# A change to a kernel

A Trainium2 kernel in raw Bass. Each change is traced through the code before it is run; then its result is given, and at the end why.

## The inputs

From the reference program:

~~~python
D_MODEL = 1024
BATCH = 1
SEQ = 1024
DEPTH = 2
DEC_BATCH = 8
DEC_SEQ = 1
PAST_LEN = 2048
PAGE_SIZE = 128
N_AB = (DEPTH + 1) // 2
N_C = DEPTH // 2
D_A = D_MODEL // 2
DK_A = 128
H_A = D_A // DK_A
DV_A = D_A // H_A
CHUNK_A = 64
D_B = D_MODEL // 2
HD_B = 64
H_B = D_B // HD_B
N_KV_B = 2
REP_B = H_B // N_KV_B
CMP_BLOCK = 32
CMP_STRIDE = 16
CMP_HIDDEN = 2 * HD_B
SEL_BLOCK = 64
N_SEL = 16
N_LOCAL = 2
WINDOW = 512
WIN_BLOCK = 128
QB_SEL = 64
D_C = D_MODEL
CHUNK_C = 128
G_C = 8
GC_DIM = D_C // G_C
D_FF = 4 * D_MODEL
A_COLS = 4 * D_A
KV_COLS = 2 * N_KV_B * HD_B
B_COLS = D_B + 3 * KV_COLS + 3 * H_B
AB_COLS = A_COLS + B_COLS
ATT_SCALE = HD_B ** -0.5
EPS = 1e-6
BIG = 1e6
kernel_name = "hgrn2_nsa_gmlp_hybrid_step"
_drawn_inputs = setup_inputs
def setup_inputs(seed: int = 0) -> dict:
    key = jax.random.key(seed)
    ks = jax.random.split(key, 32)
    nrm = lambda k, shape, scale: jax.random.normal(k, shape, jnp.float32) * scale
    n_pages = PAST_LEN // PAGE_SIZE
    n_pool = (DEC_BATCH * n_pages * 5) // 4
    w_buf = min(WINDOW, PAST_LEN)
    page_table = jax.random.permutation(ks[0], n_pool)[:DEC_BATCH * n_pages].reshape(DEC_BATCH, n_pages).astype(jnp.int32)
    return {
        "x_prompt": nrm(ks[1], (BATCH, SEQ, D_MODEL), 1.0),
        "x_sample": nrm(ks[2], (DEC_BATCH, DEC_SEQ, D_MODEL), 1.0),
        "cache_cmp_kv": nrm(ks[3], (N_AB, n_pool, PAGE_SIZE, 2, N_KV_B, HD_B), 1.0),
        "cache_sel_kv": nrm(ks[4], (N_AB, n_pool, PAGE_SIZE, 2, N_KV_B, HD_B), 1.0),
        "state_win_kv": nrm(ks[5], (N_AB, DEC_BATCH, w_buf, 2, N_KV_B, HD_B), 1.0),
        "state_hgrn": nrm(ks[6], (N_AB, DEC_BATCH, H_A, DK_A, DV_A), 0.5),
        "page_table": page_table,
        "norm_mix": 1.0 + nrm(ks[7], (DEPTH, D_MODEL), 0.1),
        "norm_ffn": 1.0 + nrm(ks[8], (DEPTH, D_MODEL), 0.1),
        "norm_final": 1.0 + nrm(ks[9], (D_MODEL,), 0.1),
        "w_in_ab": nrm(ks[10], (N_AB, D_MODEL, AB_COLS), D_MODEL ** -0.5),
        "w_out_ab": nrm(ks[11], (N_AB, D_A + D_B, D_MODEL), (D_A + D_B) ** -0.5),
        "hgrn_lower_bounds": nrm(ks[12], (N_AB, D_A), 0.5),
        "hgrn_norm": 1.0 + nrm(ks[13], (N_AB, DV_A), 0.1),
        "cmp_pe": nrm(ks[14], (N_AB, 2, CMP_BLOCK, HD_B), 0.1),
        "cmp_w1": nrm(ks[15], (N_AB, 2, CMP_BLOCK * HD_B, CMP_HIDDEN), (CMP_BLOCK * HD_B) ** -0.5),
        "cmp_w2": nrm(ks[16], (N_AB, 2, CMP_HIDDEN, HD_B), CMP_HIDDEN ** -0.5),
        "w_in_c": nrm(ks[17], (N_C, D_MODEL, 2 * D_C), D_MODEL ** -0.5),
        "ln_c_g": 1.0 + nrm(ks[18], (N_C, D_C), 0.1),
        "ln_c_b": nrm(ks[19], (N_C, D_C), 0.1),
        "w_s": nrm(ks[20], (N_C, G_C, CHUNK_C, CHUNK_C), CHUNK_C ** -0.5),
        "b_s": 1.0 + nrm(ks[21], (N_C, G_C, CHUNK_C), 0.1),
        "w_out_c": nrm(ks[22], (N_C, D_C, D_MODEL), D_C ** -0.5),
        "w_ffn1": nrm(ks[23], (DEPTH, D_MODEL, D_FF), D_MODEL ** -0.5),
        "w_ffn2": nrm(ks[24], (DEPTH, D_FF, D_MODEL), D_FF ** -0.5),
    }
def setup_inputs(seed=0):
    import zlib
    import numpy as np
    out = dict(_drawn_inputs(seed))
    spreads = {}
    factors = {}
    for name, (base, spread) in spreads.items():
        noise = np.random.default_rng([zlib.crc32(name.encode()), seed]).standard_normal(out[name].shape)
        drawn = base * np.exp(spread * noise) if base else spread * noise
        out[name] = __import__('jax').numpy.asarray(drawn.astype(out[name].dtype))
    for name, factor in factors.items():
        out[name] = (out[name] * factor).astype(out[name].dtype)
    return out
~~~

## The kernel

This version passes the check below. Parts that the changes do not touch are left out, as marked.

~~~python
from contextlib import ExitStack
import concourse.bass as bass
from concourse import mybir
F32 = mybir.dt.float32
F32R = mybir.dt.float32r
BF16 = mybir.dt.bfloat16
I32 = mybir.dt.int32
U8 = mybir.dt.uint8
ALU = mybir.AluOpType
ACT = mybir.ActivationFunctionType
AX = mybir.AxisListType
P = 128
D = 1024
SEQ = 1024
NB = 8
T = SEQ + NB
TC = T // 3
KT = D // P
NT = SEQ // P
NH = 4
# ... lines 21 to 28 left out
UNIT = 1024
def build(nc, x_prompt, x_sample, cache_cmp, cache_sel, state_win, state_hgrn, page_table,
# ... lines 31 to 35 left out
    with ctx:
        A = KT * T * 4
        base = (nc.sbuf_base + 31) // 32 * 32
        R_H = base
        R_X = R_H + A
        R_W = R_X + 2 * A
        R_G = R_W + 2 * 4 * UNIT + 4 * 8 * UNIT
        R_C = R_G + 2 * A
        def at(name, off, shape, dt=F32):
            return nc.alloc_sbuf_tensor_at(name, shape, dt, offset=off)
        cpos = [R_C]
        def const(name, shape, dt=F32):
            n = 1
            for s in shape[1:]:
                n *= s
            n *= {F32: 4, I32: 4, BF16: 2, U8: 1}[dt]
            t = nc.alloc_sbuf_tensor_at(name, shape, dt, offset=cpos[0])
            cpos[0] += (n + 31) // 32 * 32
            assert cpos[0] <= nc.sbuf_usable_end
            return t
        def sem(name):
            return ctx.enter_context(nc.semaphore(name))
        psum = ctx.enter_context(nc.psum_tensor("psum", [P, 8, 512], F32))
# ... lines 59 to 62 left out
        ident = const("ident", [P, P])
        ones = const("ones", [P, P])
        identb = const("identb", [P, P], BF16)
        causal_neg = const("causal_neg", [P, P], BF16)
        window_neg = const("window_neg", [P, P], BF16)
        small = const("small", [P, 5 * KT + 1 + NH])
        gains = small[:, 0:5 * KT].rearrange("p (n k) -> p n k", n=5)
        hgain = small[:, 5 * KT:5 * KT + 1]
        lbound = const("lbound", [P, 2, NH])
        epsc = const("epsc", [P, 1])
# ... lines 73 to 78 stand in the diff
        wraw = at("wraw", R_W, [P, 2, UNIT])
        whl = at("whl", R_W + 8 * UNIT, [P, 4, 2, UNIT], F32R)
# ... lines 81 to 102 left out
        part_hi = [at(f"part_hi{x}", off, [P, 2, HT], F32R) for x, off in enumerate(OPERANDS)]
        part_lo = [at(f"part_lo{x}", off + 2 * 4 * HT, [P, 2, HT], F32R) for x, off in enumerate(OPERANDS)]
        part_raw = [at(f"part_raw{x}", off + 2 * 4 * HT, [P, 2, HT]) for x, off in enumerate(OPERANDS)]
# ... lines 106 to 116 left out
        wsT = at("wsT", R_H + 12288, [P, 8, P])
        bsb = at("bsb", R_H + 16384, [P, 8, P])
# ... lines 119 to 124 stand in the diff
        ytok = at("ytok", R_X + A, [P, NT, D])
        ytok_s = at("ytok_s", R_W, [NB, D])
# ... lines 127 to 129 left out
        s_x = [sem(f"tokens_landed_or_hidden_spilled{part}") for part in range(3)]
        s_xT = sem("token_transposes")
        s_h0 = sem("residual_started")
        w_landed = [sem("w_landed0"), sem("w_landed1")]
        w_hi = sem("w_hi")
# ... lines 135 to 140 stand in the diff
        n_std = sem("norm_std")
        n_r = sem("norm_rstd")
        n_b = sem("norm_rstd_spread")
        n_R = sem("norm_rstd_ready")
        n_hi = sem("norm_hi")
        n_lo = sem("norm_lo")
# ... lines 147 to 149 left out
        s_spill = sem("spilled")
# ... lines 151 to 155 left out
        def link(eng, ins):
            s, k = (dve_c, "dve") if eng == "dve" else (act_c, "act")
            chain[k] += 1
            ins.then_inc(s, 1)
            return s, chain[k]
        stores = [0]
        def store(eng, dst, src):
            stores[0] += 16
            eng.dma_start(dst, src).then_inc(s_out, 16)
        phases = {}
# ... lines 166 to 168 left out
            nunits[0] += n
        for name, n in (("ab_t", 16), ("ab_n", 10), ("ab_out", 8), ("ffn0", 2), ("c_v", 8), ("c_u", 8), ("c_out", 8), ("ffn1", 2)):
# ... lines 171 to 181 stand in the diff
            for x in range(4):
                sp.dma_start(hT[:, 2 * x:2 * x + 2, :].rearrange("p k t -> p (k t)"),
                             h_spill[:, 2 * x * T:(2 * x + 2) * T]).then_inc(s_reload[x], 16)
        def sp_ffn(sp, layer, first):
            w1 = w_ffn1[layer].rearrange("(k p) n -> p k n", p=P)
            w2 = w_ffn2[layer].rearrange("(k p) n -> p k n", p=P)
            def fast_unit(u):
                if u <= 2:
                    if u == 1:
                        sp.wait_ge(w_ready, first + 2)
                    else:
                        sp.wait_ge(unit_done, first - 1)
# ... lines 194 to 197 left out
            def tiles_made(u, m):
                if u == 0:
                    sp.wait_ge(sA, act_at(layer, f"q{m}"))
                elif m == 0:
# ... lines 202 to 255 left out
            sp.dma_start(m_spill, hT[:, :, :].rearrange("p k t -> p (k t)")).then_inc(s_spill, 16)
# ... lines 257 to 366 left out
        def pool_split(pool, first, count):
            def unit(u, o):
                s, r = u % 4, u % 2
                pool.wait_ge(w_landed[r], o * 8 + 16 * (u // 2 + 1))
                if u >= 4:
                    pool.wait_ge(unit_done, o + (u - 3))
                raw = wraw[:, r, :]
# ... lines 374 to 385 left out
                    for j in range(4):
                        unit(start + j, i * 4)
# ... lines 388 to 393 stand in the diff
                    pe.wait_ge(tiles[0], tiles[1] + (k + 1))
                for n, (wh, ah) in enumerate(PASSES):
# ... lines 396 to 407 left out
        def bank_thirds(bank):
            return psum[:, bank, 0:TC]
        def bank_halves(bank):
            return psum[:, bank, 0:TC].rearrange("p (h t) -> p h t", h=2)
        def t_product_pair(pe, slot, rhs, inc, tiles, inside, freed=None, passes=PASSES, halves=False):
            cut, bank_of = (by_halves, bank_halves) if halves else (by_thirds, bank_thirds)
            steps = [(k, b) for k in range(KT) for b in range(2)]
            if freed:
                steps[1], steps[2] = steps[2], steps[1]
            for k, b in steps:
# ... lines 418 to 423 left out
                if freed and k == 0:
                    pe.wait_ge(freed[0], freed[1] + b)
                for n, (wh, ah) in enumerate(passes):
# ... lines 427 to 432 left out
        def n_product(pe, slot, bank, tile, inc, n_inc):
            lo, m = tile * P, (P if tile < NT else NB)
            for k in range(KT):
                for n, (wh, ah) in enumerate(PASSES):
                    w = whl[:, slot:slot + 2, wh, k * P:(k + 1) * P]
                    last = pe.matmul(psum[0:m, bank, 0:256].rearrange("m (a b) -> m a b", a=2),
# ... lines 439 to 444 stand in the diff
                    inside()
                pe.wait_ge(tiles[0], tiles[1] + (k + 1))
                if k == 0:
                    pe.wait_ge(f_h, 7 + t0 // 3 + F0)
                for t in range(t0, t1):
                    for n, (wh, ah) in enumerate(PASSES):
                        last = pe.matmul(psum[:, t, 0:256].rearrange("m (a b) -> m a b", a=2),
                                         (xhi, xlo)[ah][:, k, t * P:(t + 1) * P],
# ... lines 453 to 456 left out
        def act_high(act, n, h_wait, x_free, k0=0, k1=KT):
            for k in range(k0, k1):
                h_wait(act, k)
                if k == 0 and x_free:
                    act.wait_ge(unit_done, x_free)
                act.activation(xhi[:, k, :], hT[:, k, :], ACT.Copy, scale=gains[:, n, k:k + 1]).then_inc(n_hi, 1)
        def act_high_behind(act, n, h_wait, last_unit):
            for k in range(KT):
# ... lines 465 to 467 left out
                else:
                    act.wait_ge(unit_done, last_unit)
                act.activation(xhi[:, k, :], hT[:, k, :], ACT.Copy, scale=gains[:, n, k:k + 1]).then_inc(n_hi, 1)
        def dve_low(dve, n, k):
            dve.wait_ge(n_hi, 8 * n + k + 1)
            dve.scalar_tensor_tensor(xlo[:, k, :], hT[:, k, :], gains[:, n, k:k + 1], xhi[:, k, :].bitcast(F32),
                                     ALU.mult, ALU.subtract).then_inc(n_lo, 1)
# ... lines 475 to 505 left out
        def act_std(act, n):
            act.wait_ge(n_sum, n)
            act.activation(rstd[:, 1, 0:NT], psum[:, 7, 0:NT], ACT.Sqrt, bias=epsc[:, 0:1], scale=1.0 / D).then_inc(n_std, 1)
            act.activation(rstd[0:NB, 1, NT:NT + 1], psum[0:NB, 7, NT:NT + 1], ACT.Sqrt, bias=epsc[0:NB, 0:1],
                           scale=1.0 / D).then_inc(n_std, 1)
        STDS = {0: 2, 2: 4, 4: 6}
        def dve_rstd(dve, n):
            dve.wait_ge(n_std, STDS[n])
            link("dve", dve.reciprocal(rstd[:, 2, 0:NT], rstd[:, 1, 0:NT]))
            dve.reciprocal(rstd[0:NB, 2, NT:NT + 1], rstd[0:NB, 1, NT:NT + 1]).then_inc(n_r, 1)
        n_ss = sem("norm_sums_broadcast")
        n_ms = sem("norm_mean_squares")
        def pe_square_sums_sample(pe, layer):
            pe.wait_ge(n_acc, 7 * (2 * layer + 1))
            pe.matmul(psum[:, 6, 0:NB], ones[:, :], acc_mlp[:, SEQ:T], start=True, stop=True).then_inc(n_ss, 1)
# ... lines 521 to 525 left out
        def dve_factor_sample(dve, layer, dst):
            dve.wait_ge(n_ss, layer + 1)
            dve.tensor_scalar(dst[:, SEQ:T], psum[:, 6, 0:NB], 1.0 / D, EPS, ALU.mult, ALU.add).then_inc(n_ms, 1)
# ... lines 529 to 542 left out
        def act_spread(act, i, dst):
            act.wait_ge(n_b, 2 * i + 1)
            act.activation(dst[:, 0:SEQ].rearrange("p (a t) -> p a t", a=2), psum[:, 6:8, :], ACT.Copy).then_inc(n_R0, 1)
            act.wait_ge(n_b, 2 * i + 2)
            act.activation(dst[:, SEQ:T], psum[:, 6, 0:NB], ACT.Copy).then_inc(n_R, 1)
        n_R0 = sem("norm_rstd_prompt_ready")
        def act_first(act):
# ... lines 550 to 561 left out
            for k, until in enumerate((1, 1, 4, 8, 12, 17, 17, 17)):
# ... lines 563 to 568 left out
                if k == KT - 2:
# ... lines 570 to 572 left out
                    act.activation(rstd[0:NB, 1, NT:NT + 1], rstd[0:NB, 0, NT:NT + 1], ACT.Sqrt, bias=epsc[0:NB, 0:1],
                                   scale=1.0 / D).then_inc(n_std, 1)
# ... lines 575 to 712 left out
        def pe_ffn(pe, layer, first):
# ... lines 714 to 717 left out
            for u in range(1, 16):
                for i in range(7):
                    pair = banks_of(u)[i]
# ... lines 721 to 752 left out
                    for k in range(4):
                        for n, (wh, ah) in enumerate(PASSES):
                            for h in range(2):
                                last = pe.matmul(psum[:, 2 * pair + h, 0:QT], fast_weights(first, u, i, wh)[:, k, :],
                                                 fast_operand(i, ah)[:, k, h * QT:(h + 1) * QT],
                                                 start=(k == 0 and n == 0 and not joins), stop=(k == 3 and n == 2),
                                                 skip_group_check=joins)
# ... lines 760 to 801 left out
        def act_ffn(act, layer, first, behind=None):
            gain = gains[:, 2 * layer + 1, :]
            def high(u, i):
# ... lines 805 to 812 left out
                else:
                    act.wait_ge(v_pool, pool_at(layer, f"{u}." + ("s1", "s2", "s4", "s3")[i - 3]))
                if n < 6:
                    act.wait_ge(unit_done, first + n // 2)
# ... lines 817 to 822 left out
            def first_relu(m):
                act.wait_ge(unit_done, first + 2)
# ... lines 825 to 829 left out
            def rows_free(u):
                if u <= 2:
                    act.wait_ge(s_spill, 16 * (5 + 2 * layer))
# ... lines 833 to 860 left out
            for k in range(4):
                act.activation(ssum[:, S_T1, k, :], hT[:, k, 0:HT], ACT.Copy, scale=gain[:, k:k + 1]).then_inc(sA, 1)
# ... lines 863 to 868 left out
            for k in range(4):
                act.activation(ssum[:, S_T3, k, :], hT[:, k, HT:T], ACT.Copy, scale=gain[:, k:k + 1]).then_inc(sA, 1)
# ... lines 871 to 925 left out
        def last_tile(dve):
            dve.wait_ge(v_pool, pool_at(1, "with_residual"))
            for c in range(3):
                cols = slice(c * TC, (c + 1) * TC)
# ... lines 930 to 933 left out
        def dve_ffn(dve, layer, first, behind=None):
# ... lines 935 to 967 left out
            def rows_free(u):
                if u <= 2:
                    dve.wait_ge(s_spill, 16 * (5 + 2 * layer))
# ... lines 971 to 1055 left out
                dve.tensor_tensor(thirds(hT[:, n, :]), thirds(hT[:, n, :]), pset(n % 2), ALU.add).then_inc(f_h, 1)
                if behind and 1 <= n < 6:
                    behind(n - 1)
# ... lines 1059 to 1069 stand in the diff
        c_us = sem("gmlp_u_scaled")
        c_u = sem("gmlp_u_gelu")
        c_mix = sem("gmlp_mixed")
# ... lines 1073 to 1077 left out
        def sp_gmlp(sp):
            sp.wait_ge(n_lo, 8 * 2 + 8)
            sp.wait_ge(n_sq, 8 * 2)
            sp.dma_start(h_spill, hT[:, :, :].rearrange("p k t -> p (k t)")).then_inc(s_spill, 16)
            sp.wait_ge(s_spill, 16 * 6)
# ... lines 1083 to 1096 left out
        def pool_gmlp_low(pool):
            for g in range(8):
                pool.wait_ge(c_hi, g + 1)
                pool.tensor_tensor(xlo[:, g, :], uT[:, g, :], xhi[:, g, :].bitcast(F32), ALU.subtract)\
                    .then_inc(c_lo, 1)
        def pe_gmlp(pe):
            for pair in range(4):
                u = phases["c_v"] + 2 * pair
                pe.wait_ge(w_ready, u + 2)
                if pair == 0:
# ... lines 1107 to 1120 stand in the diff
                    pe.wait_ge(c_tril, 1)
                    for g in range(8):
# ... lines 1123 to 1125 left out
                u = phases["c_u"] + k
                pe.wait_ge(w_ready, u + 1)
                if k < 2:
                    pe.wait_ge(c_v, 36)
                else:
                    pe.wait_ge(c_us, k - 1)
                t_product(pe, u % 4, k % 2, (xhi, xlo), 0, KT, P, 0, unit_done)
            pe.wait_ge(c_vn, 9)
            pe.wait_ge(c_mw, 9)
            for g in range(8):
# ... lines 1136 to 1143 left out
                pe.matmul(psum[:, s + 2, 0:NB], vCs[:, g * P:(g + 1) * P], i8w[:, g, :],
                          start=True, stop=True).then_inc(c_mix, 1)
            for n in range(KT):
# ... lines 1147 to 1152 left out
                t_product(pe, u % 4, n % 2, (xhi, xlo), 0, KT, P, 0, unit_done, (c_lo, 0) if n == 0 else None,
                          x_free if n == KT - 1 else None)
        def act_gmlp(act):
# ... lines 1156 to 1175 stand in the diff
                act.wait_ge(c_us, k + 1)
                act.activation(uT[:, k, :], uT[:, k, :], ACT.Gelu_apprx_tanh).then_inc(c_u, 1)
# ... lines 1178 to 1180 left out
            for g in range(8):
                act.wait_ge(c_y, g + 1)
                act.activation(xhi[:, g, :], uT[:, g, :], ACT.Copy).then_inc(c_hi, 1)
        def dve_gmlp(dve):
            def scaled(k):
                dve.wait_ge(unit_done, phases["c_u"] + k + 1)
# ... lines 1187 to 1200 stand in the diff
                dve.bn_aggr(vagg[0:m, t, 0:2], vstat[0:m, t, :, :]).then_inc(c_st, 1)
            scaled(0)
# ... lines 1203 to 1209 left out
            for t in range(NT + 1):
                m = P if t < NT else NB
                src = vC[:, t, :] if t < NT else vCs[:, :]
                s, v = link("dve", dve.tensor_scalar(src, src, vagg[0:m, t, 0:1], vagg[0:m, t, 3:4],
                                                     ALU.subtract, ALU.mult))
                dve.wait_ge(s, v)
                s, v = link("dve", dve.tensor_tensor(src, src, lng[0:m, :], ALU.mult))
                dve.wait_ge(s, v)
                dve.tensor_tensor(src, src, lnb[0:m, :], ALU.add).then_inc(c_vn, 1)
# ... lines 1219 to 1225 left out
            for g in range(8):
                b = 3 * (g % 2)
                dve.wait_ge(c_mix, g + 1)
                dve.wait_ge(c_u, g + 1)
# ... lines 1230 to 1235 left out
                u3 = uT[:, g, 0:SEQ].rearrange("p (c t) -> p c t", t=P)
                dve.tensor_tensor(u3, u3, mixed, ALU.mult).then_inc(c_y, 1)
                dve.wait_ge(c_y, g + 1)
            for n in range(KT):
# ... lines 1240 to 1243 left out
                dve.wait_ge(unit_done, phases["c_out"] + n + 1)
# ... lines 1245 to 1255 left out
        kvst_s = at("kvst_s", R_H + 27488, [NB, 256])
        gateT = at("gateT", R_H + 19296, [56, T])
# ... lines 1258 to 1263 stand in the diff
        kE = at("kE", R_X, [P, NH, T])
        hatt = at("hatt", R_X + A, [P, NH, T])
# ... lines 1266 to 1271 left out
        hss = const("hss", [P, 3, NH])
        oss = at("oss", R_H + 32608, [P, 3, NH * NB])
        lmask = const("lmask", [P, 7, 64], U8)
        diag = const("diag", [P, 64])
# ... lines 1276 to 1288 left out
        T_COLS = [0, 3 * 512, 512, 4 * 512]
        N_COLS = [1024, 2560, 2816, 3072, 1280]
        V_PAIR = {0: 0, 4: 256}
        AB_END = phases["ab_n"] + 10
        def sp_ab(sp):
            w = w_in_ab[0]
            units = [wcols(w, T_COLS[j // 4] + P * (j % 4), P) for j in range(16)]
            sp_units(sp, phases["ab_t"] + 2, units[2:4])
            sp.wait_ge(n_lo, 8)
            for x in range(4):
                sp_units(sp, phases["ab_t"] + 4 + x, units[4 + x:5 + x])
                sp.dma_start(h_spill[:, 2 * x * T:(2 * x + 2) * T],
                             hT[:, 2 * x:2 * x + 2, :].rearrange("p k t -> p (k t)")).then_inc(s_spill, 16)
            sp_units(sp, phases["ab_t"] + 8, units[8:])
# ... lines 1303 to 1309 stand in the diff
                sp.wait_ge(a_v, 9 * (x + 2))
                cols = slice(256 * x, 256 * x + 256)
                sp.dma_start(kvs[0:SEQ, cols].rearrange("(i p) c -> p i c", p=P), kvst[:, :, :]).then_inc(a_st, 16)
                sp.dma_start(kvs[SEQ:T, cols], kvst_s[:, :]).then_inc(a_st, 16)
                dst = prompt[x][0, 0].rearrange("(i p) a g d -> p i (a g d)", p=P)
                sp.dma_start(dst, kvst[:, :, :] if x < 2 else kvst[:, 4:8, :]).then_inc(a_st, 16)
                if x < 2:
                    dst = sample[x][0].rearrange("b t a g d -> (b t) (a g d)")
# ... lines 1318 to 1325 stand in the diff
            pe.wait_ge(w_ready, 1)
            inside = {k: lambda k=k: pe_columns(pe, k + 2) for k in range(1, KT - 2)}
# ... lines 1328 to 1330 left out
            t_product_pair(pe, 0, (xhi, xlo), unit_done, (n_lo, 0), inside, passes=((0, 0), (1, 0), (0, 1)))
            for u in range(2, 16):
                pe.wait_ge(w_ready, u + 1)
                pe.wait_ge(a_ps, u - 1)
                t_product(pe, u % 4, u % 2, (xhi, xlo), 0, KT, P, 0, unit_done)
            pe.wait_ge(a_wgs, 4)
            pe.wait_ge(a_ps, 15)
            for k in range(KT):
                for n in range(2):
                    for c in range(3):
                        last = pe.matmul(psum[0:56, c, 0:TC], wgs[:, k, :], (xhi, xlo)[n][:, k, c * TC:(c + 1) * TC],
                                         start=(k == 0 and n == 0), stop=(k == KT - 1 and n == 1))
            last.then_inc(a_g, 1)
            for pair in range(5):
                u = phases["ab_n"] + 2 * pair
# ... lines 1346 to 1353 stand in the diff
                        pe.wait_ge(a_gs, 1)
                    if n == 6:
                        for i in range(NT + 1):
                            m = P if i < NT else NB
                            last = pe.matmul(psum[0:m, 6, 24 * i:24 * i + 24], gateT[:, i * P:i * P + m],
                                             fold[:, :], start=True, stop=True)
# ... lines 1360 to 1367 stand in the diff
            act.activation(lbound[:, 0, :], lbound[:, 1, :], ACT.Exp).then_inc(s_lb, 1)
            for u in range(12):
# ... lines 1370 to 1378 left out
            for t in range(NT + 1):
                m = P if t < NT else NB
                act.activation(gates[0:m, t, :], psum[0:m, 6, 24 * t:24 * t + 24], ACT.Sigmoid,
                               scale=rstd[0:m, 2, t:t + 1]).then_inc(a_gs, 1)
# ... lines 1383 to 1401 left out
        def dve_ab(dve):
# ... lines 1403 to 1405 left out
            for u in range(16):
                kind, j = u // 4, u % 4
                dve.wait_ge(unit_done, u + 1)
                dst = thirds((qT, gT, fT, qB)[kind][:, j, :])
                r = thirds(qB[:, NH - 1, :])
                if kind < 3:
                    dve.tensor_tensor(dst, pset(u % 2), r, ALU.mult).then_inc(a_ps, 1)
                else:
                    dve.scalar_tensor_tensor(dst, pset(u % 2), 0.125, r, ALU.mult, ALU.mult).then_inc(a_ps, 1)
                if u == 1:
                    dve_masks(dve)
                if u == 2:
# ... lines 1418 to 1441 stand in the diff
                        dve.wait_ge(g_f0, NH)
                        for half in range(2):
                            cols = slice(512 * half, 512 * half + 512)
                            dve.tensor_scalar(kE[:, :, cols], fT[:, :, cols], -1.0, 1.0, ALU.mult, ALU.add)\
# ... lines 1446 to 1507 left out
        rows = at("rows", R_W, [P, 2, 4, 512])
# ... lines 1509 to 1558 left out
        def differences(dve, x, part=slice(0, 4)):
# ... lines 1560 to 1593 left out
        def pages(eng, table, dst, numbers, sem_):
# ... lines 1595 to 1599 left out
        def gather(pool, table, dst, b, sem_):
# ... lines 1601 to 1605 left out
        def pool_mid(pool):
# ... lines 1607 to 1611 left out
            pool.wait_ge(unit_done, AB_END)
# ... lines 1613 to 1632 left out
        def dve_mid(dve):
            def place(l, j):
                n = 4 * l + j
                dve.wait_ge(g_mm, n + 1)
                src = psum[:, 5 + n % 2, :].rearrange("p (x t) -> p x t", x=8)
                dst = att[:, 8 * j:8 * j + 8, :]
# ... lines 1639 to 1644 left out
            def update(l, a):
                cols = slice(512 * a, 512 * a + 512)
                if l == 0:
                    dve.tensor_tensor(qT[:, :, cols], qT[:, :, cols], fT[:, :, cols], ALU.mult).then_inc(g_up, 1)
# ... lines 1649 to 1681 left out
            def joined(x):
# ... lines 1683 to 1690 left out
                for z in range(2):
                    own_ = psum[:, 2 + k, 128 * z:128 * z + 128].rearrange("p (g m) -> p g m", g=2)[:, :, 0:n]
                    dst = hid[:, k, :, :].rearrange("p g (m z) -> p z g m", z=2)[:, z, :, 0:min(n, 64)]
# ... lines 1694 to 1697 left out
            def state(c):
                dve.wait_ge(g_kv, c + 1)
                src = psum[:, 6, :].rearrange("p (h e) -> p h e", h=NH)
                if c == 0:
                    dve.tensor_copy(hS[:, 0, :, :], src).then_inc(g_S, 1)
# ... lines 1703 to 1723 left out
            dve.wait_ge(unit_done, AB_END)
            dve.tensor_scalar(kE[:, :, SEQ:T], fT[:, :, SEQ:T], -1.0, 1.0, ALU.mult, ALU.add).then_inc(g_k0, 1)
# ... lines 1726 to 1753 left out
            dve.scalar_tensor_tensor(gT[:, :, SEQ:T], oss[:, 0, :].rearrange("p (h b) -> p h b", h=NH), hgain,
                                     gT[:, :, SEQ:T], ALU.mult, ALU.mult).then_inc(g_ys, 1)
# ... lines 1756 to 1789 left out
        def act_mid(act):
            def pairs(x, part=slice(0, 4)):
                c, k = divmod(x, 2)
                for gi, half, g in half_groups(x)[part]:
# ... lines 1794 to 1796 left out
                    if x < JOINED:
                        dst = xq[k][:, g, :].rearrange("p (e n) -> p e n", e=8)[:, :, 64 * half:64 * half + 64]
                        src = psum[:, gi % 2, :].rearrange("p (n e) -> p e n", e=8)
                    else:
                        dst = xp[k][:, 0:2, :, g, 32 * half:32 * half + 32]
                        src = psum[:, gi % 2, :].rearrange("p (m z e) -> p z e m", z=2, e=8)
                    act.activation(dst, src, ACT.Copy).then_inc(m_xp, 1)
            def gelu(x):
                c, k = divmod(x, 2)
                n = NCMP_P if c == 0 else NCMP_S
                if x < JOINED:
                    act.wait_ge(m_h, x + 1)
                    w = NCMP_P + 2 if c == 0 else NCMP_S
                    src = psum[:, 2 + k, 0:2 * w].rearrange("p (g n) -> p g n", g=2)[:, :, 0:n]
                else:
                    act.wait_ge(m_hp, x - JOINED + 1)
                    src = hid[:, k, :, 0:n]
# ... lines 1814 to 1889 left out
            for j in range(4):
                if j == 2:
                    act.wait_ge(g_ssum, 1)
                    act.activation(oss[:, 2, :], psum[:, 7, 64:64 + NH * NB], ACT.Sqrt, bias=epsc[:, 0:1],
                                   scale=1.0 / P).then_inc(g_sstd, 1)
# ... lines 1895 to 2259 left out
        def pe_nsa(pe):
# ... lines 2261 to 2264 left out
            def scores(n):
                kind, i, h = jobs[n]
                k = soft_no[n]
                B = 2 * (k % 2)
# ... lines 2269 to 2302 left out
                for b0 in range(0, nb, 4):
# ... lines 2304 to 2306 left out
                    bank = B + b0 // 4
                    cols = slice((lo + b0) * P, (lo + b0) * P + w)
                    pe.matmul(psum[:, bank, 0:w], qhl[:, i % 2, h, :], kh[:, bg, cols], start=True, stop=False)
                    last = pe.matmul(psum[:, bank, 0:w], qhl[:, i % 2, h, :], kl[bg][:, cols], start=False, stop=True)
                    if edge:
                        last = pe.matmul(psum[:, bank, 0:P], identb[:, :], window_neg[:, :], start=False, stop=True,
                                         skip_group_check=True)
                    if diag_:
                        c0 = (nb - 1 - b0) * P
                        last = pe.matmul(psum[:, bank, c0:c0 + P], identb[:, :], causal_neg[:, :], start=False, stop=True,
                                         skip_group_check=True)
# ... lines 2318 to 2348 left out
            def values(n):
# ... lines 2350 to 2355 left out
                bank = 6 + gq % 2
# ... lines 2357 to 2460 left out
        def dve_nsa(dve):
            weighted = {}
            def maxima(n):
# ... lines 2464 to 2466 left out
                B = 2 * (k % 2)
# ... lines 2468 to 2867 left out
        def pe_sample(pe):
# ... lines 2869 to 2891 left out
            def values(p):
# ... lines 2893 to 2896 left out
                for e in range(4):
                    for i in range(4):
                        t = slice(32 * i, 32 * i + 32)
                        if selected(p):
                            last = pe.matmul(psum[t, (6, 3)[n // 4], 0:P], pts[:, n % 4, e, t],
                                             srows[BUFFER[n]][i][:, 256 * e + P:256 * e + 2 * P],
                                             start=(n % 4 == 0 and e == 0), stop=(n % 4 == 3 and e == 3),
                                             skip_group_check=True)
                        else:
                            b = 4 * n + i
                            last = pe.matmul(psum[t, 7, P * n:P * n + P], ptw[:, n, e, t],
                                             wrow[(b // 2) % 2][:, b % 2, e, P:2 * P], start=(e == 0), stop=(e == 3),
                                             skip_group_check=True)
                done(last)
            def other_branches():
                pe.wait_ge(sD, DVE_S["ow"])
                pe.matmul(psum[:, 7, 256:256 + R], ident[:, :], zeroc[:, 0:1].to_broadcast([P, R]), start=True, stop=False,
                          skip_group_check=True)
                for b in range(NB):
                    c = slice(256 + b * HB, 256 + b * HB + HB)
                    pe.matmul(psum[:, 7, c], vcs[0:NCMP_S, b, :], ptc[0:NCMP_S, b * HB:(b + 1) * HB], start=False, stop=False,
                              skip_group_check=True)
# ... lines 2919 to 2950 left out
            done(pe.matmul(psum[:, 7, 256:256 + R], kvnew[:, 384:512], pnT[:, :], start=False, stop=True,
                           skip_group_check=True))
# ... lines 2953 to 2965 left out
        def first_out_unit(pe, c, k0, k1):
# ... lines 2967 to 2974 left out
            if c == 2 and k1 == KT:
                last.then_inc(unit_done, 1)
# ... lines 2977 to 3006 left out
        def dve_sample(dve):
# ... lines 3008 to 3048 left out
            for p in range(1, LAST + 1):
# ... lines 3050 to 3054 left out
                if p == 6:
                    dve.wait_ge(sP, PE_S[f"V{place('s3')}"])
# ... lines 3057 to 3106 left out
        def dve_about(dve):
            for n in range(KT):
# ... lines 3109 to 3112 left out
                dve.wait_ge(unit_done, phases["ab_out"] + n + 1)
# ... lines 3114 to 3126 left out
        def pe_columns(pe, k):
            for part, (k0, k1) in enumerate(X_PARTS):
                if k == k0:
                    pe.wait_ge(s_x[part], 16)
# ... lines 3131 to 3142 left out
        def dve_first(dve):
# ... lines 3144 to 3150 left out
            for k in range(KT):
# ... lines 3152 to 3156 left out
                if k == KT - 2:
# ... lines 3158 to 3160 left out
                    dve.tensor_copy(rstd[0:NB, 0, NT:NT + 1], xss[0:NB, 0, NT:NT + 1]).then_inc(x_rd, 1)
# ... lines 3162 to 3206 left out
        def act_last(act):
            act.activation(ysum[:, 2, 0:1], epsc[:, 0:1], ACT.Sqrt, bias=epsc[:, 0:1])
            for s in range(NT + 1):
# ... lines 3210 to 3214 left out
                act.activation(ysum[0:m, 1, s:s + 1], ysum[0:m, 0, s:s + 1], ACT.Sqrt, bias=epsc[0:m, 0:1],
                               scale=1.0 / D).then_inc(y_sq, 1)
        def dve_last(dve):
            dve.wait_ge(y_gr, 16)
            for s in range(NT + 1):
# ... lines 3220 to 3224 left out
                dst = ytok[:, t, :] if t < NT else ytok_s[:, :]
# ... lines 3226 to 3242 left out
        def _(sp):
            for part, (k0, k1) in enumerate(X_PARTS):
                if part < 2:
                    sp_units(sp, phases["ab_t"] + part, [wcols(w_in_ab[0], P * part, P)])
                if part == 0:
# ... lines 3248 to 3253 left out
                sp.dma_start(xtok[:, :, c], x_prompt[0].rearrange("(i p) d -> p i d", p=P)[:, :, c])\
                    .then_inc(s_x[part], 16)
# ... lines 3256 to 3261 left out
            units = [wcols(w_out_ab[0], P * j, P) for j in range(8)]
            sp_units(sp, phases["ab_out"], units[:4])
            sp.wait_ge(sA, ACT_S["hi"])
            sp_reload(sp)
            sp_units(sp, phases["ab_out"] + 4, units[4:])
            sp_ffn(sp, 0, phases["ffn0"])
# ... lines 3268 to 3275 stand in the diff
            sp.wait_ge(c_y, 8)
            store(sp, chunk_v_sample.rearrange("a b c d -> (a b c) d"), vCs[:, :])
            sp.wait_ge(s_out, stores[0])
            sp_reload(sp)
            sp_units(sp, phases["c_out"] + 4, units[4:])
            sp_ffn(sp, 1, phases["ffn1"])
            sp_gain_rows(sp)
            for s, t in enumerate(Y_ORDER):
# ... lines 3284 to 3422 left out
~~~

## The check

Each version is built for the chip and then run in the instruction-level simulator with its race detector on. The run must end, and the outputs must be finite and agree with the reference within bounds. A version can fail by a data race, a semaphore race, a deadlock, NaN or inf, wrong values, a read of memory that it has not written, or a refusal by the build. The simulator fills memory that was never written with NaN and refuses most reads of bytes that still belong to an earlier tile. The race detector takes semaphore waits and drains, with what follows from them, as order. Queue order serves between TensorE's matmuls and transposes, except in the row-tile case below; on another engine it does not order a compute instruction's write after an earlier compute instruction's read, whatever the distance. It also counts as data races, when nothing orders them, two engines on one PSUM bank and 32-partition quadrant, reads included; two matmuls from different row tiles of one tiling mode into one bank and quadrant; and two Pool instructions in which different Q7 cores both read or both write the same 16 partitions, the cores being counted from each operand's start partition. A wait on an engine's compute instruction covers its earlier compute instructions. Most reads of SBUF or PSUM bytes last written under another tensor's name are refused, padding included.

## Change 1, to the kernel above

~~~diff
--- before.py
+++ after.py
@@ -73,6 +73,7 @@
         zeroc = const("zeroc", [P, 1])
         startc = const("startc", [P, 3])
         rstd = const("rstd", [P, 3, NT + 1])
+        xs = const("xs", [P, KT, NB])
         hT = at("hT", R_H, [P, KT, T])
         xhi = at("xhi", R_X, [P, KT, T], F32R)
         xlo = at("xlo", R_X + A, [P, KT, T], F32R)
@@ -119,6 +120,8 @@
         vCs = at("vCs", R_H + 20480, [NB, D])
         ws00 = at("ws00", R_H + 24576, [NB, 8])
         i8w = at("i8w", R_H + 24608, [NB, 8, NB])
+        vpart = at("vpart", R_H + 26624, [NB, 4, 256])
+        vsum = at("vsum", R_H + 30720, [NB, 256])
         vstat = at("vstat", R_H + 24864, [P, 9, 2, 6])
         vagg = at("vagg", R_H + 25760, [P, 9, 4])
         hg = at("hg", R_X, [P, KT, T])
@@ -135,6 +138,8 @@
         w_ready = sem("w_ready")
         unit_done = sem("unit_done")
         part_done = sem("part_done")
+        x_samples = sem("sample_operand_made")
+        raw_free = sem("sample_tile_product")
         n_sq = sem("norm_squares")
         n_acc = sem("norm_squares_added")
         n_sum = sem("norm_sums")
@@ -171,11 +176,13 @@
             plan(name, n)
         def wcols(w, c0, width):
             return w.rearrange("(k p) n -> p k n", p=P)[:, :, c0:c0 + width]
-        def sp_units(sp, first, sources, rows=8):
+        def sp_units(sp, first, sources, rows=8, freed=None):
             for j, src in enumerate(sources):
                 u = first + j
                 if u >= 2:
                     sp.wait_ge(w_ready, u - 1)
+                if freed and j % 2 == 0:
+                    sp.wait_ge(raw_free, freed + j // 2)
                 sp.dma_start(wraw[:, u % 2, :].rearrange("p (k n) -> p k n", k=rows), src)\
                     .then_inc(w_landed[u % 2], 16)
         def sp_reload(sp):
@@ -388,6 +395,7 @@
             for u in range(start + 4 * n, first + count):
                 unit(u, 0)
         PASSES = ((0, 0), (0, 1), (1, 0))
+        SAMPLES_FIRST = (NT,) + tuple(range(NT))
         def t_product(pe, slot, bset, rhs, k0, kn, stride, c0, inc, tiles=None, release=None):
             for k in range(kn):
                 if tiles:
@@ -439,6 +447,17 @@
                                      (xhi, xlo)[ah][:, k, lo:lo + m], w,
                                      start=(k == 0 and n == 0), stop=(k == KT - 1 and n == 2))
             last.then_inc(inc, n_inc)
+        def n_product_samples(pe, bank, x_count):
+            pe.wait_ge(x_samples, x_count)
+            for k in range(KT):
+                q = 32 * (k % 4)
+                last = pe.matmul(psum[q:q + NB, bank, 0:256].rearrange("m (a b) -> m a b", a=2),
+                                 xs[:, k, :], wraw[:, :, k * P:(k + 1) * P],
+                                 start=(k < 4), stop=(k >= 4), skip_group_check=True)
+            last.then_inc(raw_free, 1)
+        def dve_operand_samples(dve):
+            dve.tensor_tensor(xs[:, :, :], xhi[:, :, SEQ:T].bitcast(F32), xlo[:, :, SEQ:T].bitcast(F32), ALU.add)\
+                .then_inc(x_samples, 1)
         def n_products_by_k(pe, slot, inc, tiles, inside):
             for k, t0, t1 in [(k, t0, t0 + 3) for t0 in (0, 3) for k in range(4)] + [(k, 0, 6) for k in range(4, KT)]:
                 if k == 5:
@@ -1059,11 +1078,12 @@
             if behind:
                 behind(5)
                 behind(6)
-        part_cv = 40
+        part_cv = 35
         c_in = sem("gmlp_small_landed")
         c_tril = sem("gmlp_tril")
         c_wT = sem("gmlp_ws_transposed")
         c_v = sem("gmlp_v_gelu")
+        c_ss = sem("gmlp_sample_v_summed")
         c_vn = sem("gmlp_v_normed")
         c_st = sem("gmlp_stats")
         c_sd = sem("gmlp_std")
@@ -1107,14 +1127,17 @@
                     n_products_by_k(pe, u % 4, part_done, (n_lo, 8 * 2), lambda: pe_sums(pe, 2))
                 if pair == 1:
                     pe_spread(pe, 1)
-                for t in range(0 if pair else 6, NT + 1):
-                    n = pair * 9 + t
+                for t in range(6, NT + 1) if pair == 0 else SAMPLES_FIRST:
+                    n = pair * 9 + (t if pair == 0 else (t + 1) % 9)
                     if pair == 1 and t == 2:
                         pe_spread_sample(pe, 1)
                     if n >= 6:
                         pe.wait_ge(c_v, n - 5)
-                    n_product(pe, u % 4, n % 6, t, part_done if t < NT else unit_done,
-                              1 if t < NT else 2)
+                    if pair and t == NT:
+                        n_product_samples(pe, n % 6, 2)
+                    else:
+                        full = t == (NT - 1 if pair else NT)
+                        n_product(pe, u % 4, n % 6, t, unit_done if full else part_done, 2 if full else 1)
             for k in range(KT):
                 if k == 1:
                     pe.wait_ge(n_R, 3)
@@ -1156,20 +1179,28 @@
             act_std(act, 2)
             for pair in range(4):
                 u = phases["c_v"] + 2 * pair
-                for t in range(NT + 1):
-                    n = pair * 9 + t
+                for t in SAMPLES_FIRST if pair else range(NT + 1):
+                    n = pair * 9 + ((t + 1) % 9 if pair else t)
                     cols = slice(256 * pair, 256 * pair + 256)
                     if t < NT:
-                        act.wait_ge(part_done, part_cv + 8 * pair + t + 1)
+                        if pair and t == NT - 1:
+                            act.wait_ge(unit_done, u + 2)
+                        elif pair:
+                            act.wait_ge(part_done, part_cv + 8 + 7 * (pair - 1) + t + 1)
+                        else:
+                            act.wait_ge(part_done, part_cv + t + 1)
                         if n == 0:
                             act.wait_ge(n_r, 2)
                         act.activation(vC[:, t, cols], psum[:, n % 6, 0:256], ACT.Gelu_apprx_tanh,
                                        scale=rstd[:, 2, t:t + 1]).then_inc(c_v, 1)
                     else:
-                        act.wait_ge(unit_done, u + 2)
-                        act.wait_ge(s_spill, 16 * 6)
-                        act.activation(vCs[:, cols], psum[0:NB, n % 6, 0:256], ACT.Gelu_apprx_tanh,
-                                       scale=rstd[0:NB, 2, NT:NT + 1]).then_inc(c_v, 1)
+                        if pair:
+                            act.wait_ge(c_ss, pair)
+                        else:
+                            act.wait_ge(unit_done, u + 2)
+                            act.wait_ge(s_spill, 16 * 6)
+                        act.activation(vCs[:, cols], vsum[:, :] if pair else psum[0:NB, n % 6, 0:256],
+                                       ACT.Gelu_apprx_tanh, scale=rstd[0:NB, 2, NT:NT + 1]).then_inc(c_v, 1)
                         if pair == 0:
                             act_spread(act, 1, uT[:, KT - 1, :])
             for k in range(KT):
@@ -1187,14 +1218,25 @@
                 if k == 0:
                     dve.wait_ge(n_R, 3)
                 dve.tensor_tensor(thirds(uT[:, k, :]), pset(k % 2), thirds(uT[:, KT - 1, :]), ALU.mult).then_inc(c_us, 1)
+            def sum_samples(pair):
+                dve.wait_ge(raw_free, 5 + pair)
+                for j in range(4):
+                    s, v = link("dve", dve.tensor_copy(vpart[:, j, :], psum[32 * j:32 * j + NB, (9 * pair) % 6, 0:256]))
+                dve.wait_ge(s, v)
+                if pair > 1:
+                    dve.wait_ge(c_v, 9 * (pair - 1) + 1)
+                dve.tensor_reduce(vsum[:, :], vpart[:, :, :].rearrange("b j c -> b c j"), AX.X, ALU.add).then_inc(c_ss, 1)
+            dve_operand_samples(dve)
             dve_rstd(dve, 2)
             dve.wait_ge(s_spill, 16 * 6)
             s, v = link("dve", dve.memset(vagg[:, :, :], 1.0))
             dve.wait_ge(s, v)
+            for pair in range(1, 4):
+                sum_samples(pair)
             for t in range(NT + 1):
                 m = P if t < NT else NB
                 src = vC[:, t, :] if t < NT else vCs[:, :]
-                dve.wait_ge(c_v, 27 + t + 1)
+                dve.wait_ge(c_v, 27 + (t + 1) % 9 + 1)
                 for h in range(2):
                     s, v = link("dve", dve.bn_stats(vstat[0:m, t, h, :], src[:, 512 * h:512 * h + 512]))
                 dve.wait_ge(s, v)
@@ -1258,6 +1300,7 @@
         wg_raw = at("wg_raw", R_H + 28512, [P, KT, 24])
         wgs = at("wgs", R_H + 29280, [P, KT, 56], F32R)
         fold = at("fold", R_H + 31072, [56, 24])
+        part_s = at("part_s", R_H + 28512, [NB, 2, 256])
         kvs = nc.dram_tensor("kv_scratch", [T, 768], F32, kind="Internal").ap()
         q_spill = nc.dram_tensor("q_spill", [P, NH * T], F32, kind="Internal").ap()
         q0 = at("q0", R_H + 16384, [P, NH, P])
@@ -1303,7 +1346,8 @@
             sp.wait_ge(s_spill, 16 * 4)
             sp.dma_start(wg_raw[:, :, :], wcols(w, 3328, 24)).then_inc(a_wg, 16)
             units = [wcols(w, N_COLS[j // 2] + P * (j % 2), P) for j in range(10)]
-            sp_units(sp, phases["ab_n"], units[:8])
+            sp_units(sp, phases["ab_n"], units[:2])
+            sp_units(sp, phases["ab_n"] + 2, units[2:6], freed=1)
             prompt = [cmp_prompt, sel_prompt, win_prompt]
             sample = [cmp_sample, sel_sample]
             for x in range(3):
@@ -1318,8 +1362,8 @@
                 else:
                     dst = win_sample[0, :, WIN - 1].rearrange("b a g d -> b (a g d)")
                 sp.dma_start(dst, kvst_s[:, :]).then_inc(a_st, 16)
-                if x == 0:
-                    sp_units(sp, phases["ab_n"] + 8, units[8:])
+                if x < 2:
+                    sp_units(sp, phases["ab_n"] + 6 + 2 * x, units[6 + 2 * x:8 + 2 * x], freed=3 + x)
         def pe_ab(pe):
             first = phases["ab_t"]
             assert first == 0
@@ -1346,8 +1390,8 @@
                 pe.wait_ge(w_ready, u + 2)
                 if pair == 4:
                     pe.wait_ge(a_gs, 2 + NT)
-                for t in range(NT + 1):
-                    n = pair * 9 + t
+                for s, t in enumerate(SAMPLES_FIRST):
+                    n = pair * 9 + s
                     if n == 0:
                         pe.wait_ge(a_ps, 16)
                     if n == 2:
@@ -1360,8 +1404,11 @@
                         last.then_inc(a_g, 1)
                     if n >= 6:
                         pe.wait_ge(a_v, n - 5)
-                    n_product(pe, u % 4, (n + 4) % 6, t, part_done if t < NT else unit_done,
-                              1 if t < NT else 2)
+                    if t == NT:
+                        n_product_samples(pe, (n + 4) % 6, 1)
+                    else:
+                        full = t == NT - 1
+                        n_product(pe, u % 4, (n + 4) % 6, t, unit_done if full else part_done, 2 if full else 1)
         def act_ab(act):
             act_spread(act, 0, qB[:, NH - 1, :])
             act.wait_ge(s_lb0, 1)
@@ -1418,24 +1465,47 @@
                     dve_bounds(dve)
                 if u == 10:
                     dve_gate_weights(dve)
+                    dve_operand_samples(dve)
             dve.wait_ge(dve_c, chain["dve"])
             dve.wait_ge(a_ev, 12)
             for h in range(NH):
                 dve.tensor_scalar(fT[:, h, :], fT[:, h, :], lbound[:, 1, h:h + 1], lbound[:, 0, h:h + 1],
                                   ALU.mult, ALU.add).then_inc(g_f0, 1)
+            def sum_samples(dst, bank):
+                x, y = part_s[:, 0, :], part_s[:, 1, :]
+                def quarter(to, j):
+                    return link("dve", dve.tensor_copy(to, psum[32 * j:32 * j + NB, bank, 0:256]))
+                def add(part):
+                    return link("dve", dve.tensor_tensor(dst, dst, part, ALU.add))
+                quarter(dst, 0)
+                s0, v0 = quarter(x, 1)
+                s1, v1 = quarter(y, 2)
+                dve.wait_ge(s0, v0)
+                s0, v0 = add(x)
+                dve.wait_ge(s0, v0)
+                s2, v2 = add(y)
+                s3, v3 = quarter(x, 3)
+                dve.wait_ge(s3, v3)
+                s0, v0 = add(x)
+                dve.wait_ge(s0, v0)
             for pair in range(5):
                 u = phases["ab_n"] + 2 * pair
-                for t in range(NT + 1):
-                    n = pair * 9 + t
-                    if pair in (2, 3) and t == 0:
+                for s, t in enumerate(SAMPLES_FIRST):
+                    n = pair * 9 + s
+                    if pair in (2, 3) and s == 0:
                         dve.wait_ge(a_st, 64 * (pair - 1))
                     src = psum[0:(P if t < NT else NB), (n + 4) % 6, 0:256]
                     if t < NT:
-                        dve.wait_ge(part_done, 8 * pair + t + 1)
+                        if t == NT - 1:
+                            dve.wait_ge(unit_done, u + 2)
+                        else:
+                            dve.wait_ge(part_done, 7 * pair + t + 1)
                         dst = vH[:, t, V_PAIR[pair]:V_PAIR[pair] + 256] if pair in V_PAIR else kvst[:, t, :]
                     else:
-                        dve.wait_ge(unit_done, u + 2)
+                        dve.wait_ge(raw_free, pair + 1)
                         dst = vHs[:, V_PAIR[pair]:V_PAIR[pair] + 256] if pair in V_PAIR else kvst_s[:, :]
+                        sum_samples(dst, (n + 4) % 6)
+                        src = dst
                     m = P if t < NT else NB
                     dve.tensor_scalar(dst, src, rstd[0:m, 2, t:t + 1], None, ALU.mult).then_inc(a_v, 1)
                     if pair == 4 and t == NT - 1:
@@ -3268,8 +3338,10 @@
             units = [wcols(w_in_c[0], D + P * j, P) for j in range(8)]
             sp_units(sp, phases["c_v"], units[:4])
             sp_gmlp(sp)
-            sp_units(sp, phases["c_v"] + 4, units[4:])
-            sp_units(sp, phases["c_u"], [wcols(w_in_c[0], P * j, P) for j in range(8)])
+            sp_units(sp, phases["c_v"] + 4, units[4:], freed=6)
+            units = [wcols(w_in_c[0], P * j, P) for j in range(8)]
+            sp_units(sp, phases["c_u"], units[:2], freed=8)
+            sp_units(sp, phases["c_u"] + 2, units[2:])
             units = [wcols(w_out_c[0], P * j, P) for j in range(8)]
             sp_units(sp, phases["c_out"], units[:4])
             sp.wait_ge(c_mix, 8)
~~~

### Trace

1. Hunks in order.
- New const `xs` [128, 8, 8], 256 bytes per partition.
- `vpart` at R_H+26624..30720 and `vsum` at 30720..31744.
- Semaphores `x_samples`, `raw_free`.
- `sp_units` gains `freed`, waiting on `raw_free`.
- `SAMPLES_FIRST`.
- `n_product_samples` (PE reads `xs` and `wraw`, writes four quadrants of one bank) and `dve_operand_samples` (reads `xhi`, `xlo`, writes `xs`).
- `part_cv` 40 to 35, new `c_ss`.
- `pe_gmlp`, `act_gmlp`: new tile order and counts for pairs 1 to 3.
- `dve_gmlp`: operand, `sum_samples`, new `c_v` index.
- `part_s` at R_H+28512..30560.
- `sp_ab`, `pe_ab`, `dve_ab`: reordered loads, products and evacuations.
- Main SP block: `freed` for `c_v` and `c_u`.

2. Is the sample matmul legal and complete? Stationary `xs[:, k, :]` is 128x8 fp32, and moving `wraw[:, :, k*128:(k+1)*128]` is 128x2x128 fp32. The output is `psum[q:q+8, bank, 0:256]`, q = 0, 32, 64, 96. k = 0..3 use start=True, one per quadrant, and k = 4..7 accumulate on the same quadrants. The Trainium skill's PSUM page says the `first_mm` clearing covers the bank on only the quadrants written, so quadrant 32 does not clear quadrant 0. All rows are one K=128 row tile, so no row-tile conflict arises.

3. Does anything overwrite `wraw` under the PE? ab_n starts at 16. Pair 0 uses 16, 17. Unit 18 waits raw_free 1, and 20 waits 2. Units 22, 23 (x=0) wait 3, and 24, 25 (x=1) wait 4. Each is the product of the pair whose bytes are replaced. After pair 4, `rows` reuses R_W; SP waits `unit_done, AB_END`, which a later PE instruction raises. For c_v (36): unit 40 waits 6 (pair 1), 42 waits 7, c_u's first waits 8. Pair 0 of gmlp reads no raw data. The counts agree.

4. Can those waits lock up? SP at x=0 wants a_v 18, needing units 16..19, already issued. DVE's pair 2 wants a_st 64, the four stores of x=0. x=1 wants a_v 27, and units 22, 23 are already out. Unit 24 follows it, before x=2 wants a_v 36, which needs only pair 3. No cycle.

5. part_done. ab now gives 7 per pair, 35 in all. DVE waits 7*pair+t+1 for t = 0..6, and unit_done u+2 for t = 7. gmlp pair 0 gives 8, later pairs 7: ACT at pair 2, t=0 waits 35+8+7+1 = 51, matching. Stats wait c_v 27+(t+1)%9+1: t=0 gives 29, t=8 gives 28, as ACT issues them.

6. Banks. In gmlp, sample n = 9, 18, 27 use banks 3, 0, 3, as `(9 * pair) % 6` does. The next user of bank 3 is n=15, waiting c_v 10, which is the sample Gelu behind `c_ss` 1; DVE's reads are finished. In ab, n=9 uses bank 1, and n=15 waits a_v 10, after the sample scaling. n=0 uses bank 4 behind a_ps 16.

7. DVE temporaries in ab. `part_s` overlaps `wg_raw` and `wgs`. The gate product reading `wgs` is issued on PE before pair 0's samples, and DVE waits raw_free 1 first, so it is covered. Inside `sum_samples`, the wait on x's copy covers the copy to dst. The wait after `add(x)` covers y and frees x for quarter 3. `s3` covers `add(y)`, and the last add is waited. `kvst_s` is protected by the a_st wait at s == 0.

8. DVE temporaries in gmlp. Does pair 2's copy into `vpart` race with pair 1's reduce? It waits raw_free 7. PE issued that product after c_v 13, which includes ACT's c_v 10, which followed `c_ss` 1. For pair 3, raw_free 8 follows c_v 22, past 19. `vsum` is protected by c_v 10 and 19. The R_H bytes are written after `s_spill` 96. Other small tensors (lines 106 to 116) are left out.

9. kE in `dve_ab` at pair 4, t == NT-1 overwrites prompt columns of `xhi`. The wait is now unit_done u+2, the last product, so it is stronger than before.

10. First `dve_operand_samples`: at u == 10 DVE has waited `unit_done` 11. PE raised it after waiting for n_lo, so `xlo` and `xhi` are complete through PE. `xs` is waited through x_samples 1.

11. Second `dve_operand_samples`: it is the first instruction of this part of `dve_gmlp`, before `dve_rstd(dve, 2)`. It reads `xlo[:, :, SEQ:T]` for k = 0..7. Those bytes come from `dve_low`, `dve.scalar_tensor_tensor(xlo[:, k, :], ...).then_inc(n_lo, 1)`, on the same engine. What orders k = 7's write before this read? `xhi` is covered, since each `dve_low` waits n_hi. For `xlo`, no printed DVE line waits n_lo 24. `dve.wait_ge(s_spill, 16 * 6)` would cover it, since SP waits `n_lo, 8 * 2 + 8` before that spill, but it stands after the read. `dve_rstd`'s n_std wait also stands after, and PE calls `pe_sums` at k == 5, ahead of its waits for n_lo 22 to 24.

12. Does queue order suffice? The Trainium skill's Vector engine page says the pipeline drain does not make a same-engine read-after-write safe, and that a semaphore is wanted. The check counts queue order only for TensorE. Many of the kernel's own DVE dependents wait through `link`. The tail of `dve_ffn` is `behind(5)`, `behind(6)`; their bodies are left out. A wait there covers the last `xlo` write only if it names that write or an instruction issued after it, and nothing printed shows one. The WAR on `xs` is closed by DVE's earlier raw_free 5 wait.

13. Weighing: counts, banks, raw-buffer releases and temporaries hold. The space total cannot be formed, with growth of 256 bytes. The open place is the gmlp operand read of `xlo` right behind DVE's own writes, with the covering spill wait two statements too late. The forecast is a data race on `xlo`, with uncertainty from the unseen `behind` bodies.

Verdict before the run: it fails with a data race (chance of passing: 35 in 100).

### Result

The version failed with a data race.

~~~text
RaceCondition: Single-core race (core 0)
READ(xlo_63) without proper synchronization with prior op WRITE(xlo_63) which is DVE instruction #1309, but this READ is only synchronized with DVE instructions through #1308.
Prior Instruction I-12147 : DVE TensorScalarPtr wait:S[norm_hi]>=22 out=[dt.float32r@xlo_63_set+5160:[[8256, 128], [1, 1032]]] in=[dt.float32@hT_61_set+5160:[[8256, 128], [1, 1032]], dt.float32@small_54_set+21:[[45, 128], [1, 1]], dt.float32@xhi_62_set+5160:[[8256, 128], [1, 1032]]] op0=AluOpType.mult reverse0=False op1=AluOpType.subtract reverse1=False apply_transpose=False is_tensor_scalar_addr=False is_scalar_tensor_tensor=True is_tensor_tensor_scan=False negate_second_output=False  update:S[norm_lo]++1
Current Instruction I-12152 : DVE TensorTensor out=[dt.float32@xs_60_set:[[64, 128], [1, 64]]] in=[dt.float32@xhi_62_set+1024:[[8256, 128], [1032, 8], [1, 8]], dt.float32@xlo_63_set+1024:[[8256, 128], [1032, 8], [1, 8]]] op=AluOpType.add  update:S[sample_operand_made]++1
~~~

## Trying a fix

Step 11 found this. WRITE(xlo_63) is DVE #1309, `dve_low` for k = 5 (5160 = 5 * 1032, norm_hi 22); the `xs_60` READ is synchronized only through #1308. The added `dve_operand_samples(dve)` in `dve_gmlp` needs `n_lo` 24 first, which covers k = 5 to 7.

~~~diff
--- before.py
+++ after.py
@@ -1227,4 +1227,5 @@
                     dve.wait_ge(c_v, 9 * (pair - 1) + 1)
                 dve.tensor_reduce(vsum[:, :], vpart[:, :, :].rearrange("b j c -> b c j"), AX.X, ALU.add).then_inc(c_ss, 1)
+            dve.wait_ge(n_lo, 8 * 2 + 8)
             dve_operand_samples(dve)
             dve_rstd(dve, 2)
~~~

The third norm's eight `dve_low` instructions bring `n_lo` to 24, the count that `sp_gmlp` already awaits, so the wait orders every `xlo` write before the read. It should not deadlock, since the message places the k = 5 write ahead and the last two likely follow it. The `ab_t` read is covered by `unit_done` 11. The remaining risk is a second fault behind this one, such as an unseen tensor under `vpart` or `vsum`. Chance of passing: 78 in 100.

The patched version passed the check.

The run confirms the wait on `n_lo` 24 and finds no second fault, though the patched version was not run on a chip. It cures the fault and adds only the order that the read needs. The sample operand can no longer start while the last low writes are in flight; the rest of the change stays. That the last two `dve_low` calls stand ahead, and that `unit_done` 11 covers the `ab_t` read, rested partly on left-out lines; the pass supports both.

## Why change 1 failed

The rule comes from the check: among compute instructions, queue order serves only between TensorE's matmuls and transposes, the row-tile case apart, so a VectorE read of what that engine wrote earlier needs a semaphore wait or a drain before it that orders the write, directly or through another engine. Before the change, the printed readers of these `xlo` rows for this norm were PE products behind `n_lo`, and DVE did not read them here.

Harm on a chip is unclear. The Trainium skill's Vector engine page measured stale tails directly behind the writer, and one intervening DVE op removed them. Instructions may stand between the reported write and the read, but the k=7 write may stand closer; the `behind` bodies are left out.

The trace in hindsight. The forecast was right, and by the true cause. Step 11 decided it. It asked about k=7 where the message reports k=5. Recounting 51, 29, 28, the `raw_free` values and the banks gives the same numbers.

Step 12 left a doubt over the `behind` bodies, and the failing run settles it: nothing there covered #1309. Step 10 leaned on left-out lines of `t_product_pair` for the `n_lo` waits, and step 8 left other R_H tensors open. The patched version supports both, since it passes with the first operand read and the R_H placements unchanged. It also settles the space total that step 13 could not form.

To carry over. When a change adds a Vector engine read of bytes that the same engine wrote, find a semaphore wait or a drain that stands before the read and covers the last of those writes, directly or through another engine; a covering wait a few statements later does not help.
